# A change to a kernel

A Trainium2 kernel in raw Bass for eight cores. Each change is traced through the code before it is run; then its result is given, and at the end why.

## The inputs

From the reference program:

~~~python
D_MODEL = 1024
BATCH = 8
SEQ = 2048
DEPTH = 1
DEC_BATCH = 128
DEC_SEQ = 1
GLA_HEADS = 4
GLA_DK = 128
GLA_DV = 256
GLA_RANK = 16
GLA_TAU = 16.0
HGRN_HEADS = 8
HGRN_EXPAND = 128
HGRN_DV = 128
CHUNK = 64
DEEPNORM_ALPHA = (2.0 * DEPTH) ** 0.25
DEEPNORM_BETA = (8.0 * DEPTH) ** -0.25
NORM_EPS = 1e-5
GLA_K = GLA_HEADS * GLA_DK
GLA_V = GLA_HEADS * GLA_DV
HGRN_K = HGRN_HEADS * HGRN_EXPAND
HGRN_V = HGRN_HEADS * HGRN_DV
SPLITS = (GLA_K, GLA_K, GLA_V, GLA_V, GLA_RANK, HGRN_K, HGRN_K, HGRN_V, HGRN_V, D_MODEL, D_MODEL)
IN_DIM = int(sum(SPLITS))
SPLIT_POINTS = [int(s) for s in np.cumsum(SPLITS)[:-1]]
def setup_inputs(seed: int = 0) -> dict:
    key = jax.random.key(seed)
    ks = jax.random.split(key, 16)
    f32 = jnp.float32
    nrm = lambda k, shape, s: (jax.random.normal(k, shape, f32) * s)
    return {
        "x_prompt": nrm(ks[0], (BATCH, SEQ, D_MODEL), 1.0),
        "x_sample": nrm(ks[1], (DEC_BATCH, DEC_SEQ, D_MODEL), 1.0),
        "state_gla": nrm(ks[2], (DEPTH, DEC_BATCH, GLA_HEADS, GLA_DK, GLA_DV), 1.0),
        "state_hgrn": nrm(ks[3], (DEPTH, DEC_BATCH, HGRN_HEADS, HGRN_EXPAND, HGRN_DV), 0.5),
        "w_in": nrm(ks[4], (DEPTH, D_MODEL, IN_DIM), D_MODEL ** -0.5),
        "w_gate_lr": nrm(ks[5], (DEPTH, GLA_RANK, GLA_K), GLA_RANK ** -0.5),
        "b_gate_lr": nrm(ks[6], (DEPTH, GLA_K), 0.1),
        "gla_norm_g": 1.0 + nrm(ks[7], (DEPTH, GLA_HEADS, GLA_DV), 0.02),
        "w_br_gla": nrm(ks[8], (DEPTH, GLA_V, D_MODEL), DEEPNORM_BETA * GLA_V ** -0.5),
        "hgrn_lb_param": nrm(ks[9], (DEPTH + 1, HGRN_K), 0.1),
        "hgrn_norm_g": 1.0 + nrm(ks[10], (DEPTH, HGRN_HEADS, HGRN_DV), 0.02),
        "w_br_hgrn": nrm(ks[11], (DEPTH, HGRN_V, D_MODEL), DEEPNORM_BETA * HGRN_V ** -0.5),
        "w_out": nrm(ks[12], (DEPTH, D_MODEL, D_MODEL), DEEPNORM_BETA * D_MODEL ** -0.5),
        "ln_g": 1.0 + nrm(ks[13], (DEPTH, D_MODEL), 0.02),
        "ln_b": nrm(ks[14], (DEPTH, D_MODEL), 0.02),
    }
~~~

## The kernel

This version passes the check below. Parts that the changes do not touch are left out, as marked.

~~~python
import numpy as np
import concourse.bass as bass
import concourse.mybir as mybir
from concourse.bass_utils import run_bass_kernel_spmd
F32 = mybir.dt.float32
BF16 = mybir.dt.bfloat16
AF = mybir.ActivationFunctionType
ALU = mybir.AluOpType
NCORES = 8
D = 1024
T = 2048
NS = 16
TT = T + NS
NBLK = 4
BLK = 512
GA_OFF = 3072
HQ_OFF = 3088
HF_OFF = HQ_OFF + 1024
HI_OFF = HQ_OFF + 2048
HR_OFF = HQ_OFF + 3072
MGA_OFF = HQ_OFF + 4096
MGB_OFF = MGA_OFF + 1024
ALPHA = 2.0 ** 0.25
EPS = 1e-5
QSC = 128.0 ** -0.5
class Sig:
    def __init__(self, nc, name, known):
        self.s = nc.alloc_semaphore(name)
        self.n = 0
        self.events = {}
        self.known = known.get(name)
    def up(self, *tag, by=1):
        self.n += by
        self.events[tag] = self.n
        return by
    def at(self, *tag):
        return 1 if self.known is None else self.known[tag]
# ... lines 38 to 51 left out
    def i(self, h):
        return self.s % 2 if self.gla else h
    def vs(self, h):
        return slice(0, 256) if self.gla else slice(h * 128, (h + 1) * 128)
class SBAlloc:
    def __init__(self, nc):
        self.nc = nc
        self.cur = (nc.sbuf_base + 63) // 64 * 64
        self.top = nc.sbuf_top
    def alloc(self, name, shape, dtype):
        size = 2 if dtype == BF16 else 4
        for s in shape[1:]:
            size *= s
        size = (size + 63) // 64 * 64
        assert self.cur + size <= self.top, (name, self.cur, size, self.top)
        t = self.nc.alloc_sbuf_tensor_at(name, list(shape), dtype, offset=self.cur)
        self.cur += size
        return t
def build_program(known):
    nc = bass.Bass("TRN2", target_bir_lowering=False)
    dt_in = lambda n, s: nc.dram_tensor(n, list(s), F32, kind="ExternalInput").ap()
    dt_out = lambda n, s: nc.dram_tensor(n, list(s), F32, kind="ExternalOutput").ap()
# ... lines 74 to 91 left out
    R = nc.alloc_psum_tensor("R", [128, 2048], F32)
    O = nc.alloc_psum_tensor("O", [128, 1024], F32)
    X = nc.alloc_psum_tensor("X", [128, 1024], F32)
    sb = SBAlloc(nc)
# ... lines 96 to 99 left out
    ident_b = sb.alloc("identb", [128, 128], BF16)
    U4 = sb.alloc("U4", [128, 4, 128], BF16)
# ... lines 102 to 128 left out
    region2 = sb.cur
    sq = [sb.alloc(f"sq{i}", [128, 512], F32) for i in range(2)]
    g = [sb.alloc(f"g{i}", [128, 512], F32) for i in range(2)]
    region3 = sb.cur
    sb.cur = region
    wga = sb.alloc("wga", [128, 8, 16], BF16)
    wlr = sb.alloc("wlr", [16, 512], BF16)
    gaT = sb.alloc("gaT", [16, TT], BF16)
    assert sb.cur <= region2 + 4096
    sb.cur = region3
    Eb = [sb.alloc(f"Eb{i}", [128, 4, 128], F32) for i in range(2)]
    keT = [sb.alloc(f"keT{i}", [128, 4, 128], BF16) for i in range(2)]
    QI = [sb.alloc(f"QI{i}", [128, 4, 256], BF16) for i in range(2)]
    ATb = [sb.alloc(f"ATb{i}", [128, 4, 128], BF16) for i in range(2)]
    kd = [sb.alloc(f"kd{i}", [128, 4, 128], BF16) for i in range(2)]
    vbf = [sb.alloc(f"vbf{i}", [128, 4, 256], BF16) for i in range(2)]
    G = [sb.alloc(f"G{i}", [128, 2, 512], F32) for i in range(2)]
    P = sb.alloc("P", [128, 4, 256], F32)
    Sbf = [sb.alloc(f"Sbf{i}", [128, 4, 256], BF16) for i in range(2)]
    sqr = sb.alloc("sqr", [128, 2, 512], BF16)
    rst = sb.alloc("rst", [128, 2, 512], F32)
    EbL = [[sb.alloc(f"EbL{i}{h}", [128, 4], F32) for h in range(2)] for i in range(4)]
    fin = sb.alloc("fin", [128, 256], F32)
    S0 = [sb.alloc(f"S0{i}", [128, 4, 256], F32) for i in range(2)]
    S0b = sb.alloc("S0b", [128, 4, 256], BF16)
# ... lines 154 to 156 left out
    sb.cur = region
# ... lines 158 to 171 left out
    sb.cur = (nc.sbuf_base + 63) // 64 * 64 + 8 * TT * 2 + 16 * TT * 2
    xt = [sb.alloc(f"xt{i}", [128, D], F32) for i in range(8)]
    sigs = {}
    def sig(name):
        sigs[name] = Sig(nc, name, known)
        return sigs[name]
    steps = [Step(s) for s in range(32)]
    NSTEP = 32
    ntile = T // 128 + 1
    tb = [0, 413, 826, 1239, 1652, TT]
    items = [(dc, b) for dc in range(2) for b in range(3)] + [(0, 3), (1, 3), (0, 4), (1, 4)]
    items += [(dc, b) for dc in range(2, 8) for b in range(5)]
    last_of = [max(k for k, it in enumerate(items) if it[0] == dc) for dc in range(8)]
    ld_c = sig("ld_c")
    ld_lbp, ld_wga, ld_wlr, ld_gc = sig("ld_lbp"), sig("ld_wga"), sig("ld_wlr"), sig("ld_gc")
    ld_x = [sig(f"ld_x{b}") for b in range(5)]
    ld_w = [[sig(f"ld_w{i}_{j}") for j in range(4)] for i in range(2)]
    ld_S0 = [sig(f"ld_S0{i}") for i in range(2)]
    st_S0 = [sig(f"st_S0{i}") for i in range(2)]
    ld_kr, ld_vr = sig("ld_kr"), sig("ld_vr")
    st_fin = sig("st_fin")
    ld_fw = [sig(f"ld_fw{i}") for i in range(4)]
    ld_wo, ld_lng, ld_lnb = sig("ld_wo"), sig("ld_lng"), sig("ld_lnb")
    ld_xt = [sig(f"ld_xt{i}") for i in range(8)]
    st_y = [sig(f"st_y{i}") for i in range(8)]
    const_pool, const_dve, lb_act = sig("const_pool"), sig("const_dve"), sig("lb_act")
    fill_done, mm1_done, u_done = sig("fill_done"), sig("mm1_done"), sig("u_done")
    o_done, ssq_done, smp_done = sig("o_done"), sig("ssq_done"), sig("smp_done")
    f1_done, f2_done = sig("f1_done"), sig("f2_done")
    ga_act, silu_act, gate_act = sig("ga_act"), sig("silu_act"), sig("gate_act")
    sq_act, rstd_act, s_act = sig("sq_act"), sig("rstd_act"), sig("s_act")
    th_act, norm_act, warm_act = sig("th_act"), sig("norm_act"), sig("warm_act")
    mask_dve, kd_dve, st_dve = sig("mask_dve"), sig("kd_dve"), sig("st_dve")
    v_dve, scan_dve, ke_dve = sig("v_dve"), sig("scan_dve"), sig("ke_dve")
    qe_dve, on_dve, s_dve = sig("qe_dve"), sig("on_dve"), sig("s_dve")
    s0_dve, so_dve, son_dve = sig("s0_dve"), sig("so_dve"), sig("son_dve")
    mrg_dve, z_dve, ln_dve = sig("mrg_dve"), sig("z_dve"), sig("ln_dve")
    ebl_pool, qe_pool, conv_pool = sig("ebl_pool"), sig("qe_pool"), sig("conv_pool")
    t1_pool, s0b_pool, fin_pool = sig("t1_pool"), sig("s0b_pool"), sig("fin_pool")
    mt_pool, y_pool = sig("mt_pool"), sig("y_pool")
    ring = []
    bank_of = {}
    def group_step(k):
        return 4 * (k // 4) + 2 + k % 4
    def sp_program(e):
        e.dma_start(out=negb[:], in_=bgl_d).then_inc(ld_c.s, ld_c.up(by=16))
        e.dma_start(out=lbp[:], in_=lbp_d).then_inc(ld_lbp.s, ld_lbp.up(by=16))
        e.dma_start(out=gcol[:], in_=ng_d).then_inc(ld_gc.s, ld_gc.up(by=16))
        e.wait_ge(fill_done.s, fill_done.at("v", 0, 0))
        for k in range(2):
            sp_load(e, k)
        sp_rows(e, 0)
        for k in range(32):
            sl = k % 2
            e.wait_ge(s0_dve.s, s0_dve.at(k, 3))
            e.dma_start(out=s1_d[k // 4, :, 4 * (k % 4):4 * (k % 4) + 4, :], in_=S0[sl][:]).then_inc(
                st_S0[sl].s, st_S0[sl].up(k, by=16))
            if k + 1 < 32:
                sp_rows(e, k + 1)
            if k % 4 == 2:
                u = k // 4
                e.wait_ge(fin_pool.s, fin_pool.at(u, 0 if u < 4 else 1))
                e.dma_start(out=pf_d[u], in_=fin[:]).then_inc(st_fin.s, st_fin.up(u, by=16))
            if k + 2 < 32:
                e.wait_ge(st_S0[sl].s, st_S0[sl].at(k))
                e.wait_ge(s0b_pool.s, s0b_pool.at(k))
                sp_load(e, k + 2)
        e.wait_ge(st_fin.s, st_fin.at(7))
        for i in range(2):
            e.wait_ge(st_S0[i].s, st_S0[i].at(30 + i))
        e.wait_ge(son_dve.s, son_dve.at(7, 1))
        e.wait_ge(smp_done.s, smp_done.at("ro", 31))
        e.wait_ge(on_dve.s, on_dve.at(31, 1))
        e.dma_start(out=lng[:], in_=lng_d).then_inc(ld_lng.s, ld_lng.up(by=16))
        e.dma_start(out=lnb[:], in_=lnb_d).then_inc(ld_lnb.s, ld_lnb.up(by=16))
        e.wait_ge(f1_done.s, f1_done.at(last_of[5], 3))
        for ti in range(4):
            sp_x(e, ti)
        e.wait_ge(f1_done.s, f1_done.at(len(items) - 1, 3))
        for ti in range(4, 7):
            sp_x(e, ti)
        for ti in range(ntile):
            if ti + 7 < ntile:
                sp_x(e, ti + 7)
            r0 = ti * 128
            m = min(128, TT - r0)
            e.wait_ge(y_pool.s, y_pool.at(ti))
            e.dma_start(out=y_d[r0:r0 + m, :], in_=xt[ti % 8][0:m, :]).then_inc(
                st_y[ti % 8].s, st_y[ti % 8].up(ti, by=16))
        for i in range(8):
            e.wait_ge(st_y[i].s, st_y[i].at(ntile - 1 - (ntile - 1 - i) % 8))
    def sp_load(e, k):
        e.dma_start(out=S0[k % 2][:], in_=s0_d[k // 4, :, 4 * (k % 4):4 * (k % 4) + 4, :]).then_inc(
            ld_S0[k % 2].s, ld_S0[k % 2].up(k, by=16))
    def sp_rows(e, k):
        u, r = k // 4, 4 * (k % 4)
        p = u % 2
        nk = 128 if u < 4 else 256
        if k > 0:
            e.wait_ge(smp_done.s, smp_done.at("out", k - 1, 1))
        e.wait_ge(s_dve.s, s_dve.at("kt", u))
        e.dma_start(out=krow[:, :, 0:nk], in_=s_kt[p][r:r + 4, 0:nk]).then_inc(ld_kr.s, ld_kr.up(k, by=16))
        e.dma_start(out=vrow[:], in_=s_v[p][r:r + 4, :]).then_inc(ld_vr.s, ld_vr.up(k, by=16))
    def sp_x(e, ti):
        r0 = ti * 128
        m = min(128, TT - r0)
        if ti >= 8:
            e.wait_ge(st_y[ti % 8].s, st_y[ti % 8].at(ti - 8))
        e.dma_start(out=xt[ti % 8][0:m, :], in_=xtok_d[r0:r0 + m, :]).then_inc(
            ld_xt[ti % 8].s, ld_xt[ti % 8].up(ti, by=16))
    def pool_program(e):
        e.dma_start(out=wga[:].rearrange("p c t -> p (c t)"), in_=wga_d).then_inc(ld_wga.s, ld_wga.up(by=16))
        e.dma_start(out=wlr[:], in_=wlr_d).then_inc(ld_wlr.s, ld_wlr.up(by=16))
        e.dma_start(out=xT[:, :, 0:BLK], in_=xb_d[0].rearrange("p (c t) -> p c t", c=8)).then_inc(
            ld_x[0].s, ld_x[0].up(by=16))
# ... lines 287 to 293 left out
        e.memset(ident_f[:], 1.0).then_inc(const_pool.s, const_pool.up("i1"))
        e.memset(U4[:], 1.0).then_inc(const_pool.s, const_pool.up("u1"))
        e.memset(msk[:], 1.0).then_inc(const_pool.s, const_pool.up("m1"))
        e.memset(ones_g[:], 1.0 / 256.0).then_inc(const_pool.s, const_pool.up("og"))
# ... lines 298 to 302 left out
        e.affine_select(out=U4[:], in_=U4[:], pattern=[[0, 4], [1, 128]], compare_op=ALU.is_ge, fill=0.0,
                        base=0, channel_multiplier=-1).then_inc(const_pool.s, const_pool.up("U4"))
        e.wait_ge(const_pool.s, const_pool.at("m1"))
        e.memset(msk[:, :, 0:1], 0.0).then_inc(const_pool.s, const_pool.up("msk"))
        pool_ebl(e, steps[0], 0)
        for s in range(NSTEP + 1):
# ... lines 309 to 327 left out
                if s + 1 < 16:
                    pool_ebl(e, steps[s + 1], 0)
                pool_samples(e, s)
            elif st is not None:
                pool_samples(e, s)
                for h in range(2):
                    pool_ebl(e, st, h)
                    e.wait_ge(gate_act.s, gate_act.at(s, h, "E"))
                    if p is not None and s > 16:
                        e.wait_ge(o_done.s, o_done.at(s - 1, h))
                    elif s == 16:
                        e.wait_ge(o_done.s, o_done.at(s - 1, 1))
                    e.tensor_tensor(QI[h][:, :, 0:128], sq[h][:].rearrange("p (c t) -> p c t", t=128), Eb[h][:],
                                    op=ALU.mult).then_inc(qe_pool.s, qe_pool.up(s, h))
            else:
                pool_copy(e, 30)
            if p is not None and st is not None:
                pool_t1(e, p)
        for k, (dc, b) in enumerate(items):
            t0, n = tb[b], tb[b + 1] - tb[b]
            if k == 2:
                pool_copy(e, 31)
                pool_t1(e, steps[31])
                e.wait_ge(on_dve.s, on_dve.at(31, 1))
            e.wait_ge(mrg_dve.s, mrg_dve.at(k, 1))
# ... lines 353 to 370 left out
    def pool_t1(e, p):
        for j in range(2):
            e.wait_ge(rstd_act.s, rstd_act.at(p.s, "r"))
            e.tensor_tensor(G[p.w2][:, j, :], G[p.w2][:, j, :], rst[:, 0 if p.gla else j, :], op=ALU.mult).then_inc(
                t1_pool.s, t1_pool.up(p.s, j))
    def pool_weights(e, u, j):
        src = wg_d[u] if u < 4 else wh_d[u - 4]
        e.dma_start(out=wu[u % 2][:, j * 2048:(j + 1) * 2048], in_=src[:, j * 2048:(j + 1) * 2048]).then_inc(
            ld_w[u % 2][j].s, ld_w[u % 2][j].up(u, by=16))
    def pool_fw(e, dc):
        i = dc % 4
        e.dma_start(out=wu[i // 2][:, (i % 2) * 4096:(i % 2 + 1) * 4096], in_=fw_d[dc]).then_inc(
            ld_fw[i].s, ld_fw[i].up(dc, by=16))
    def pool_ebl(e, st, h):
        e.wait_ge(gate_act.s, gate_act.at(st.s, h, "E"))
        e.tensor_copy(EbL[st.s % 4][h][:], Eb[st.i(h)][:, :, 127]).then_inc(ebl_pool.s, ebl_pool.up(st.s, h))
    def pool_conv(e, p, h):
        ebl = EbL[p.s % 4][h]
        e.wait_ge(ebl_pool.s, ebl_pool.at(p.s, h))
        e.wait_ge(st_dve.s, st_dve.at(p.s, h, 3))
        for j in (range(2) if p.gla else (h,)):
            vs = slice(j * 128, (j + 1) * 128)
            e.tensor_tensor(Sbf[p.w2][:, :, vs], P[:, :, vs], ebl[:].unsqueeze(2).broadcast_to([128, 4, 128]),
                            op=ALU.mult).then_inc(conv_pool.s, conv_pool.up(p.s, j))
        if p.b == 3:
            vs = p.vs(h)
            if p.u > 0:
                e.wait_ge(st_fin.s, st_fin.at(p.u - 1))
            e.tensor_tensor(fin[:, vs], P[:, 3, vs], ebl[:, 3:4].broadcast_to([128, p.dv]), op=ALU.mult).then_inc(
                fin_pool.s, fin_pool.up(p.u, h))
    def pool_samples(e, s):
        for k in range(32):
            if group_step(k) == s:
                pool_copy(e, k)
    def pool_copy(e, k):
        e.wait_ge(s0_dve.s, s0_dve.at(k, 3))
        if k > 0:
            e.wait_ge(smp_done.s, smp_done.at("ro", k - 1))
        e.tensor_copy(S0b[:], S0[k % 2][:]).then_inc(s0b_pool.s, s0b_pool.up(k))
    def pe_bank(e, key, reader, *tag):
        n = len(ring)
        if n >= 4:
            before, before_tag = ring[n - 4]
            e.wait_ge(before.s, before.at(*before_tag))
        ring.append((reader, tag))
        bank_of[key] = R[:, n % 4 * 512:(n % 4 + 1) * 512]
        return bank_of[key]
    def pe_pair(e, key, reader, *tag):
        if len(ring) % 2:
            ring.append(ring[-4])
        n = len(ring)
        for i in range(2):
            if n >= 4:
                before, before_tag = ring[n - 4 + i]
                e.wait_ge(before.s, before.at(*before_tag))
        ring.extend([(reader, tag)] * 2)
        bank_of[key] = R[:, n % 4 * 512:(n % 4 + 2) * 512].rearrange("p (c t) -> p c t", t=256)
        return bank_of[key]
    def pe_program(e):
        e.wait_ge(ld_x[0].s, ld_x[0].at())
        e.wait_ge(ld_wga.s, ld_wga.at())
        pe_ga(e, 0)
        e.wait_ge(ld_wlr.s, ld_wlr.at())
        pe_a(e, steps[0])
        e.wait_ge(const_pool.s, const_pool.at("oh"))
        e.wait_ge(const_dve.s, const_dve.at("qi", 1))
        for s in range(NSTEP):
            st = steps[s]
            p = steps[s - 1] if s > 0 else None
            if st.gla:
                pe_gla(e, st, p)
            else:
                pe_hgrn(e, st, p)
        pe_merge(e)
        pe_final(e)
    def pe_gla(e, st, p):
        s = st.s
        pe_fm(e, st, "q", 0)
# ... lines 449 to 499 left out
    def pe_ga(e, b):
        n = BLK if b < 4 else NS
        bank = pe_bank(e, ("ga", b), ga_act, b)
        for c in range(8):
            mm = e.matmul(bank[0:16, 0:n], lhsT=wga[:, c, :], rhs=xT[:, c, b * BLK:b * BLK + n], start=(c == 0),
                          stop=(c == 7))
        mm.then_inc(fill_done.s, fill_done.up("ga", b))
    def pe_a(e, st):
        bank = pe_bank(e, ("a", st.s), gate_act, st.s, 0, "x")
        e.wait_ge(ga_act.s, ga_act.at(st.b))
        e.matmul(bank, lhsT=wlr[:, st.u * 128:(st.u + 1) * 128], rhs=gaT[:, st.t0:st.t0 + BLK], start=True,
                 stop=True).then_inc(fill_done.s, fill_done.up("a", st.s))
    def pe_wait_weights(e, st, base):
        if st.b == 0:
            e.wait_ge(ld_w[st.slot][base // 2048].s, ld_w[st.slot][base // 2048].at(st.u))
    def pe_fm(e, st, name, h):
# ... lines 516 to 527 left out
        bank = pe_bank(e, (name, st.s, h), reader, *tag)
        for c in range(8):
            col = base + c * width + h * 128
            mm = e.matmul(bank, lhsT=wu[st.slot][:, col:col + 128], rhs=xT[:, c, st.t0:st.t0 + BLK], start=(c == 0),
                          stop=(c == 7))
        mm.then_inc(fill_done.s, fill_done.up(name, st.s, h))
    def pe_v(e, st, i):
        if i == 0:
            pe_wait_weights(e, st, st.wv)
        bank = pe_bank(e, ("v", st.s, i), v_dve, st.s, i)
        for j in range(2):
            for c in range(8):
                t0 = st.t0 + (2 * i + j) * 128
                mm = e.matmul(bank[:, j * 256:(j + 1) * 256], lhsT=xT[:, c, t0:t0 + 128],
                              rhs=wu[st.slot][:, st.wv + c * 256:st.wv + (c + 1) * 256], start=(c == 0), stop=(c == 7))
        mm.then_inc(fill_done.s, fill_done.up("v", st.s, i))
    def pe_mm1(e, p, h):
        i = p.i(h)
        e.wait_ge(ke_dve.s, ke_dve.at(p.s, h))
        if p.gla:
            e.wait_ge(qe_dve.s, qe_dve.at(p.s, 0))
        else:
            e.wait_ge(qe_pool.s, qe_pool.at(p.s, h))
        bank = pe_pair(e, ("m", p.s, h), kd_dve, p.s, h)
        for c in range(4):
            mm = e.matmul(bank[:, c, :], lhsT=keT[i][:, c, :], rhs=QI[i][:, c, :], start=True, stop=True)
        mm.then_inc(mm1_done.s, mm1_done.up(p.s, h))
    def pe_update(e, p, h):
        i = p.i(h)
        vs = p.vs(h)
        e.wait_ge(kd_dve.s, kd_dve.at(p.s, h))
        if h == 0:
            e.wait_ge(v_dve.s, v_dve.at(p.s, 1))
            if p.s > 0:
                e.wait_ge(rstd_act.s, rstd_act.at(p.s - 1, "ln"))
        for c in range(4):
            x0 = c * 256 if p.gla else h * 512 + c * 128
            e.matmul(X[:, x0:x0 + p.dv], lhsT=kd[i][:, c, :], rhs=vbf[p.w2][:, c, vs], start=True, stop=True).then_inc(
                u_done.s, u_done.up(p.s, h, c))
    def pe_output(e, p, h):
        i = p.i(h)
        e.wait_ge(mask_dve.s, mask_dve.at(p.s, h))
        for j in (range(2) if p.gla else (h,)):
            e.wait_ge(conv_pool.s, conv_pool.at(p.s, j))
            if p.s > 0:
                e.wait_ge(on_dve.s, on_dve.at(p.s - 1, j))
            for c in range(4):
                out = O[:, j * 512 + c * 128:j * 512 + (c + 1) * 128]
                first = p.b == 0 and c == 0
                mm = e.matmul(out, lhsT=vbf[p.w2][:, c, j * 128:(j + 1) * 128], rhs=ATb[i][:, c, :], start=True,
                              stop=first)
                if not first:
                    prev = Sbf[1 - p.w2][:, 3, j * 128:(j + 1) * 128] if c == 0 else Sbf[p.w2][:, c - 1,
                                                                                               j * 128:(j + 1) * 128]
                    mm = e.matmul(out, lhsT=prev, rhs=QI[i][:, c, 0:128], start=False, stop=True)
            mm.then_inc(o_done.s, o_done.up(p.s, j))
    def pe_ssq(e, p):
        e.wait_ge(sq_act.s, sq_act.at(p.s, 0))
        if p.gla:
            e.matmul(X[:, 0:512], lhsT=ones_g[:], rhs=sqr[:, 0, :], start=True, stop=False)
            mm = e.matmul(X[:, 0:512], lhsT=ones_g[:], rhs=sqr[:, 1, :], start=False, stop=True)
        else:
            e.matmul(X[:, 0:512], lhsT=ones_h[:], rhs=sqr[:, 0, :], start=True, stop=True)
            e.wait_ge(sq_act.s, sq_act.at(p.s, 1))
            mm = e.matmul(X[:, 512:1024], lhsT=ones_h[:], rhs=sqr[:, 1, :], start=True, stop=True)
        mm.then_inc(ssq_done.s, ssq_done.up(p.s))
    def pe_early(e, s):
        for k in range(32):
            if group_step(k) == s - 1:
                pe_readout(e, k)
    def pe_mid(e, s):
        st = steps[s]
        for k in range(32):
            if group_step(k) == s:
                pe_outer(e, k)
        if st.b == 0:
            pe_sample(e, st.u)
    def pe_late(e, s):
        if s % 4 == 1:
            pe_keys(e, s // 4)
        if s % 4 == 2 and s >= 6:
            pe_sample_ssq(e, (s - 6) // 4)
    def pe_sample(e, u):
        st = steps[4 * u]
        bank = pe_bank(e, ("smp", u), s_dve, "v", u)
# ... lines 613 to 630 left out
        for c in range(8):
            mm = e.matmul(bank[0:NS, 256:512], lhsT=xT[:, c, T:TT], rhs=w[:, st.wv + c * 256:st.wv + (c + 1) * 256],
                          start=(c == 0), stop=(c == 7))
        mm.then_inc(smp_done.s, smp_done.up("p", u))
    def pe_keys(e, u):
        p = u % 2
        e.wait_ge(s_dve.s, s_dve.at("kb", u))
        bank = pe_bank(e, ("kt", u), s_dve, "kt", u)
        for h in range(1 if u < 4 else 2):
            mm = e.matmul(bank[0:NS, h * 128:(h + 1) * 128], lhsT=s_kb[p][:, h, :], rhs=ident_b[:], start=True,
                          stop=True)
        mm.then_inc(smp_done.s, smp_done.up("kt", u))
    def pe_outer(e, k):
        u = k // 4
        e.wait_ge(ld_kr.s, ld_kr.at(k))
        e.wait_ge(ld_vr.s, ld_vr.at(k))
        for i in range(2):
            bank = pe_bank(e, ("out", k, i), s0_dve, k, 2 * i + 1)
            for j in range(2):
# ... lines 650 to 653 left out
                else:
                    for h in range(2):
                        hs = slice(h * 128, (h + 1) * 128)
                        mm = e.matmul(bank[:, j * 256 + h * 128:j * 256 + (h + 1) * 128], lhsT=krow[:, n, hs],
                                      rhs=vrow[:, n, hs], start=True, stop=True)
            mm.then_inc(smp_done.s, smp_done.up("out", k, i))
    def pe_readout(e, k):
        u = k // 4
        p = u % 2
        e.wait_ge(s0b_pool.s, s0b_pool.at(k))
        bank = pe_bank(e, ("ro", k), so_dve, k)
        for n in range(4):
            for j in range(2):
                q = 4 * (k % 4) + n
                mm = e.matmul(bank[:, j * 4 + n:j * 4 + n + 1], lhsT=S0b[:, n, j * 128:(j + 1) * 128],
                              rhs=s_qb[p][:, 0 if u < 4 else j, q:q + 1], start=True, stop=True)
        mm.then_inc(smp_done.s, smp_done.up("ro", k))
    def pe_sample_ssq(e, u):
        e.wait_ge(s_act.s, s_act.at("sq", u))
        bank = pe_bank(e, ("ssq", u), s_act, "ln", u)
        if u < 4:
            e.matmul(bank[:, 0:NS], lhsT=ones_g[:], rhs=s_sq[:, 0, :], start=True, stop=False)
            mm = e.matmul(bank[:, 0:NS], lhsT=ones_g[:], rhs=s_sq[:, 1, :], start=False, stop=True)
        else:
            mm = e.matmul(bank[:, 0:2 * NS], lhsT=ones_h[:], rhs=s_sq[:].rearrange("p j t -> p (j t)"), start=True,
                          stop=True)
        mm.then_inc(smp_done.s, smp_done.up("ssq", u))
    def pe_merge(e):
        p = steps[31]
        for k, (dc, b) in enumerate(items):
# ... lines 684 to 686 left out
            for i in range(4):
# ... lines 688 to 714 left out
                for c in range(8):
# ... lines 716 to 719 left out
                    mm = e.matmul(bank[:, 0:n], lhsT=w[:, w0 + c * 128:w0 + (c + 1) * 128], rhs=rhs, start=(c == 0),
                                  stop=(c == 7))
                mm.then_inc(f1_done.s, f1_done.up(k, i))
    def pe_final(e):
        e.wait_ge(ld_wo.s, ld_wo.at())
        for ti in range(ntile):
# ... lines 726 to 731 left out
            for hh in range(2):
                for c in range(8):
                    mm = e.matmul(bank[0:m, hh * 512:(hh + 1) * 512], lhsT=mT[:, c, r0:r0 + m],
                                  rhs=wo[:, c, hh * 512:(hh + 1) * 512], start=(c == 0), stop=(c == 7))
            mm.then_inc(f2_done.s, f2_done.up(ti))
    def act_program(e):
        e.wait_ge(const_dve.s, const_dve.at("lbdiff"))
        e.activation(out=c0[:], in_=c2[:], func=AF.Tanh, scale=0.5).then_inc(lb_act.s, lb_act.up("th"))
        e.wait_ge(const_dve.s, const_dve.at("lb"))
# ... lines 741 to 800 left out
        for ti in range(ntile):
# ... lines 802 to 807 left out
            e.activation(out=sqj[0:m, :], in_=x[0:m, :], func=AF.Square, bias=nm[ti % 4][0:m, :],
                         accum_out=vs2[ti % 4][0:m, :]).then_inc(norm_act.s, norm_act.up(ti, "sq"))
            e.wait_ge(norm_act.s, norm_act.at(ti, "sq"))
            e.activation(out=r[0:m, 0:1], in_=vs2[ti % 4][0:m, :], func=AF.Ln, scale=1.0 / D,
                         bias=eps2[0:m, :]).then_inc(norm_act.s, norm_act.up(ti, "ln"))
# ... lines 813 to 818 left out
    def act_normed(e, ti):
        m = min(128, TT - ti * 128)
        x, r = xt[ti % 8], rs2[ti % 4]
        e.wait_ge(ln_dve.s, ln_dve.at(ti, "shift"))
        e.activation(out=x[0:m, :], in_=x[0:m, :], func=AF.Identity, scale=r[0:m, 0:1], bias=r[0:m, 1:2]).then_inc(
            norm_act.s, norm_act.up(ti, "x"))
    def act_ga(e, b):
        t0, n = (b * BLK, BLK) if b < 4 else (T, NS)
        e.wait_ge(fill_done.s, fill_done.at("ga", b))
        e.activation(out=gaT[:, t0:t0 + n], in_=bank_of["ga", b][0:16, 0:n], func=AF.Copy).then_inc(
            ga_act.s, ga_act.up(b))
    def act_silu_r(e, st, j):
        e.wait_ge(fill_done.s, fill_done.at("r", st.s, j))
        if st.s >= 2:
            e.wait_ge(on_dve.s, on_dve.at(st.s - 2, j))
        e.activation(out=G[st.w2][:, j, :], in_=bank_of["r", st.s, j], func=AF.Silu).then_inc(
            silu_act.s, silu_act.up(st.s, "r", j))
    def act_gla_gate(e, st):
# ... lines 837 to 839 left out
        if s >= 2:
            e.wait_ge(ke_dve.s, ke_dve.at(s - 2, 0))
        e.activation(out=g[i][:], in_=bank_of["a", s], func=AF.Exp, scale=-1.0, bias=negb[:, st.u:st.u + 1]).then_inc(
            gate_act.s, gate_act.up(s, 0, "x"))
        e.wait_ge(gate_act.s, gate_act.at(s, 0, "x"))
# ... lines 845 to 853 left out
    def act_squares(e, p):
        e.wait_ge(o_done.s, o_done.at(p.s, 1))
        e.activation(out=sqr[:].rearrange("p j t -> p (j t)"), in_=O[:], func=AF.Square).then_inc(
            sq_act.s, sq_act.up(p.s, 0))
    def act_square(e, p, h):
        e.wait_ge(o_done.s, o_done.at(p.s, h))
        e.activation(out=sqr[:, h, :], in_=O[:, h * 512:(h + 1) * 512], func=AF.Square).then_inc(
            sq_act.s, sq_act.up(p.s, h))
    def act_rstd(e, p):
        n = 512 if p.gla else 1024
        r = rst[:].rearrange("p j t -> p (j t)")[:, 0:n]
        e.wait_ge(ssq_done.s, ssq_done.at(p.s))
        if p.s > 0:
            e.wait_ge(t1_pool.s, t1_pool.at(p.s - 1, 1))
        e.activation(out=r, in_=X[:, 0:n], func=AF.Ln, scale=1.0, bias=eps_t[:]).then_inc(
            rstd_act.s, rstd_act.up(p.s, "ln"))
        e.wait_ge(rstd_act.s, rstd_act.at(p.s, "ln"))
        e.activation(out=r, in_=r, func=AF.Exp, scale=-0.5).then_inc(rstd_act.s, rstd_act.up(p.s, "r"))
# ... lines 872 to 885 left out
    def act_sample_square(e, u):
        e.wait_ge(so_dve.s, so_dve.at(4 * u + 3))
        e.activation(out=s_sq[:], in_=so[u % 2][:], func=AF.Square).then_inc(s_act.s, s_act.up("sq", u))
    def act_sample_second(e, s):
        if s % 4 == 1:
# ... lines 891 to 912 left out
    def act_sample_rstd(e, u):
        n = 1 if u < 4 else 2
        e.wait_ge(smp_done.s, smp_done.at("ssq", u))
        if u > 0:
            e.wait_ge(s_dve.s, s_dve.at("t", u - 1))
        e.activation(out=s_rs[:, 0:n, :].rearrange("p j t -> p (j t)"), in_=bank_of["ssq", u][:, 0:n * NS],
                     func=AF.Ln, scale=1.0, bias=eps_t[:]).then_inc(s_act.s, s_act.up("ln", u))
        e.wait_ge(s_act.s, s_act.at("ln", u))
        e.activation(out=s_rs[:, 0:n, :], in_=s_rs[:, 0:n, :], func=AF.Exp, scale=-0.5).then_inc(
            s_act.s, s_act.up("r", u))
    def act_merge(e):
        p = steps[31]
        e.wait_ge(ke_dve.s, ke_dve.at(31, 1))
        e.wait_ge(qe_pool.s, qe_pool.at(31, 1))
        for k, (dc, b) in enumerate(items):
# ... lines 928 to 944 left out
    def dve_program(e):
        e.memset(eps_t[:], EPS).then_inc(const_dve.s, const_dve.up("eps"))
        e.memset(one_t[:], 1.0).then_inc(const_dve.s, const_dve.up("one"))
        e.memset(eps2[:], EPS / (ALPHA * ALPHA)).then_inc(const_dve.s, const_dve.up("eps2"))
        e.wait_ge(ld_c.s, ld_c.at())
        e.tensor_scalar(negb[:], negb[:], -1.0, None, op0=ALU.mult).then_inc(const_dve.s, const_dve.up("negb"))
        e.wait_ge(ld_lbp.s, ld_lbp.at())
        e.tensor_tensor(c2[:], lbp[:, 0:8], lbp[:, 8:16], op=ALU.subtract).then_inc(
            const_dve.s, const_dve.up("lbdiff"))
        e.wait_ge(lb_act.s, lb_act.at("th"))
        e.tensor_scalar(c1[:], c0[:], -0.25, 0.25, op0=ALU.mult, op1=ALU.add).then_inc(
            const_dve.s, const_dve.up("c1"))
        e.tensor_scalar(nc1[:], c0[:], 0.25, -0.25, op0=ALU.mult, op1=ALU.add).then_inc(
            const_dve.s, const_dve.up("nc1"))
        e.tensor_scalar(c2[:], c0[:], 0.25, 0.75, op0=ALU.mult, op1=ALU.add).then_inc(
            const_dve.s, const_dve.up("lb"))
        e.wait_ge(const_pool.s, const_pool.at("ident"))
        e.tensor_copy(ident_b[:], ident_f[:]).then_inc(const_dve.s, const_dve.up("identb"))
        e.wait_ge(const_dve.s, const_dve.at("identb"))
        for i in range(2):
            e.tensor_copy(QI[i][:, :, 128:256], ident_b[:].unsqueeze(1).broadcast_to([128, 4, 128])).then_inc(
                const_dve.s, const_dve.up("qi", i))
        e.wait_ge(const_pool.s, const_pool.at("msk"))
        e.wait_ge(ld_gc.s, ld_gc.at())
        dve_scan(e, steps[0], 0)
        for s in range(NSTEP):
            st = steps[s]
            p = steps[s - 1] if s > 0 else None
            pp = steps[s - 2] if s > 1 else None
            if st.gla:
                dve_gla_query(e, st)
            if p is not None:
                dve_masked(e, p, 0)
            if st.gla:
# ... lines 979 to 994 left out
            else:
# ... lines 996 to 999 left out
                for h in range(p.nh):
                    dve_state(e, p, h)
                dve_on(e, pp, 1)
                dve_mid(e, s)
                dve_small(e, s)
                dve_scan(e, st, 0)
                dve_v(e, st, 0)
                dve_scan(e, st, 1)
                dve_late(e, s)
                dve_v(e, st, 1)
                for h in range(2):
                    e.wait_ge(gate_act.s, gate_act.at(s, h, "I"))
                    e.scalar_tensor_tensor(keT[h][:].rearrange("p c t -> p (c t)"), th[h][:], 1.0, g[h][:], op0=ALU.add,
                                           op1=ALU.mult).then_inc(ke_dve.s, ke_dve.up(s, h))
            if s % 4 == 2 and s >= 6:
                dve_sample_on(e, (s - 6) // 4)
        dve_merge(e)
        dve_final(e)
    def dve_gla_query(e, st):
        s, i = st.s, st.i(0)
        e.wait_ge(fill_done.s, fill_done.at("q", s, 0))
        e.wait_ge(gate_act.s, gate_act.at(s, 0, "E"))
        e.scalar_tensor_tensor(QI[i][:, :, 0:128], bank_of["q", s, 0].rearrange("p (c t) -> p c t", t=128), QSC,
                               Eb[i][:], op0=ALU.mult, op1=ALU.mult).then_inc(qe_dve.s, qe_dve.up(s, 0))
    def dve_gla_key(e, st):
        s, i = st.s, st.i(0)
        e.wait_ge(fill_done.s, fill_done.at("k", s, 0))
        e.wait_ge(gate_act.s, gate_act.at(s, 0, "I"))
        e.tensor_tensor(keT[i][:].rearrange("p c t -> p (c t)"), bank_of["k", s, 0], g[i][:], op=ALU.mult).then_inc(
            ke_dve.s, ke_dve.up(s, 0))
    def dve_masked(e, p, h):
        i = p.i(h)
        e.wait_ge(mm1_done.s, mm1_done.at(p.s, h))
        m = bank_of["m", p.s, h]
        e.tensor_tensor(ATb[i][:], m[:, :, 0:128], U4[:], op=ALU.mult).then_inc(mask_dve.s, mask_dve.up(p.s, h))
        e.tensor_copy(kd[i][:], m[:, :, 128:256]).then_inc(kd_dve.s, kd_dve.up(p.s, h))
    def dve_state(e, p, h):
        vs = p.vs(h)
        e.wait_ge(ebl_pool.s, ebl_pool.at(p.s, h))
        for c in range(4):
            x0 = c * 256 if p.gla else h * 512 + c * 128
            add = X[:, x0:x0 + p.dv]
            e.wait_ge(u_done.s, u_done.at(p.s, h, c // 2 * 2 + 1 if p.gla else 3))
            if c == 0 and p.b == 0:
                e.tensor_copy(P[:, 0, vs], add).then_inc(st_dve.s, st_dve.up(p.s, h, 0))
                continue
            if c > 0:
                e.wait_ge(st_dve.s, st_dve.at(p.s, h, c - 1))
                decay = EbL[p.s % 4][h][:, c - 1:c]
            else:
                e.wait_ge(st_dve.s, st_dve.at(p.s - 1, h, 3))
                decay = EbL[(p.s - 1) % 4][h][:, 3:4]
            e.scalar_tensor_tensor(P[:, c, vs], P[:, (c + 3) % 4, vs], decay, add, op0=ALU.mult,
                                   op1=ALU.add).then_inc(st_dve.s, st_dve.up(p.s, h, c))
    def dve_scan(e, st, h):
        i = st.i(h)
        e.wait_ge(gate_act.s, gate_act.at(st.s, h, "ln"))
        e.tensor_tensor_scan(g[i][:], msk[:].rearrange("p c t -> p (c t)"), g[i][:], 0.0, op0=ALU.mult,
                             op1=ALU.add).then_inc(scan_dve.s, scan_dve.up(st.s, h))
    def dve_v(e, st, i):
        e.wait_ge(fill_done.s, fill_done.at("v", st.s, i))
        e.tensor_copy(vbf[st.w2][:, 2 * i:2 * i + 2, :].rearrange("p c t -> p (c t)"),
                      bank_of["v", st.s, i]).then_inc(v_dve.s, v_dve.up(st.s, i))
    def dve_on(e, p, j):
        vc = p.vc0 + j
        e.wait_ge(t1_pool.s, t1_pool.at(p.s, j))
        e.scalar_tensor_tensor(onT[:, vc, p.t0:p.t0 + BLK], O[:, j * 512:(j + 1) * 512], gcol[:, vc:vc + 1],
                               G[p.w2][:, j, :], op0=ALU.mult, op1=ALU.mult).then_inc(on_dve.s, on_dve.up(p.s, j))
    def dve_early(e, s):
        for k in range(32):
            if group_step(k) == s - 1:
                dve_readout(e, k)
    def dve_mid(e, s):
        for k in range(32):
            if group_step(k) == s:
                dve_update(e, k)
        if s % 4 == 0:
            u = s // 4
            raw = sraw[u % 2]
            n = 80 if u < 4 else 96
            e.wait_ge(smp_done.s, smp_done.at("p", u))
            e.tensor_copy(raw[:, 0:n], bank_of["smp", u][:, 0:n]).then_inc(s_dve.s, s_dve.up("raw", u))
            e.tensor_copy(s_v[u % 2][:], bank_of["smp", u][0:NS, 256:512]).then_inc(s_dve.s, s_dve.up("v", u))
    def dve_small(e, s):
        if s % 4 != 1:
# ... lines 1085 to 1087 left out
        if u < 4:
            e.wait_ge(s_dve.s, s_dve.at("raw", u))
            e.tensor_scalar(qb[:, 0, :], raw[:, 48:64], QSC, None, op0=ALU.mult).then_inc(
                s_dve.s, s_dve.up("qb", u))
            e.tensor_copy(kb[:, 0, :], raw[:, 64:80]).then_inc(s_dve.s, s_dve.up("kb", u))
        else:
            e.wait_ge(s_act.s, s_act.at("silu", u))
            e.tensor_copy(qb[:].rearrange("p j t -> p (j t)"), raw[:, 32:64]).then_inc(s_dve.s, s_dve.up("qb", u))
            for h in range(2):
                hd = 2 * (u - 4) + h
                e.tensor_scalar(kb[:, h, :], raw[:, h * NS:(h + 1) * NS], c1[:, hd:hd + 1], c1[:, hd:hd + 1],
                                op0=ALU.mult, op1=ALU.add).then_inc(
                    s_dve.s, s_dve.up("kb", u) if h == 1 else s_dve.up("kb0", u))
    def dve_late(e, s):
        if s % 4 != 1:
            return
        u = s // 4
        nk = 128 if u < 4 else 256
        e.wait_ge(smp_done.s, smp_done.at("kt", u))
        e.tensor_copy(s_kt[u % 2][:, 0:nk], bank_of["kt", u][0:NS, 0:nk]).then_inc(s_dve.s, s_dve.up("kt", u))
    def dve_update(e, k):
        u = k // 4
        S = S0[k % 2]
# ... lines 1111 to 1125 left out
    def dve_readout(e, k):
        u = k // 4
        r = 4 * (k % 4)
        e.wait_ge(smp_done.s, smp_done.at("ro", k))
        e.tensor_copy(so[u % 2][:, :, r:r + 4],
                      bank_of["ro", k][:, 0:8].rearrange("p (j n) -> p j n", n=4)).then_inc(so_dve.s, so_dve.up(k))
    def dve_sample_on(e, u):
        raw, o = sraw[u % 2], so[u % 2]
# ... lines 1134 to 1138 left out
        for j in range(2):
            sl = slice(r0 + j * NS, r0 + (j + 1) * NS)
            e.tensor_tensor(s_t[:, j, :], raw[:, sl], s_rs[:, 0 if u < 4 else j, :], op=ALU.mult).then_inc(
                s_dve.s, s_dve.up("t", u) if j == 1 else s_dve.up("t0", u))
        e.wait_ge(s_dve.s, s_dve.at("t", u))
        for j in range(2):
            e.scalar_tensor_tensor(onT[:, vc0 + j, T:TT], o[:, j, :], gcol[:, vc0 + j:vc0 + j + 1], s_t[:, j, :],
                                   op0=ALU.mult, op1=ALU.mult).then_inc(son_dve.s, son_dve.up(u, j))
    def dve_merge(e):
        p = steps[31]
# ... lines 1149 to 1155 left out
        for k, (dc, b) in enumerate(items):
# ... lines 1157 to 1170 left out
            e.scalar_tensor_tensor(m1[k % 2][:, 0:n], tha[k % 2][:, 0:n], 1.0, bank_of["mg", k, 2][:, 0:n], op0=ALU.add,
                                   op1=ALU.mult).then_inc(mrg_dve.s, mrg_dve.up(k, 0))
            e.wait_ge(f1_done.s, f1_done.at(k, 3))
            e.wait_ge(th_act.s, th_act.at(k, 1))
            e.scalar_tensor_tensor(thb[k % 2][:, 0:n], thb[k % 2][:, 0:n], 1.0, bank_of["mg", k, 3][:, 0:n], op0=ALU.add,
                                   op1=ALU.mult).then_inc(mrg_dve.s, mrg_dve.up(k, 1))
    def dve_final(e):
        e.wait_ge(ld_lng.s, ld_lng.at())
        for ti in range(ntile):
# ... lines 1180 to 1186 left out
            e.wait_ge(z_dve.s, z_dve.at(ti))
            e.tensor_scalar(nm[q][0:m, :], zs[q][0:m, :], -1.0 / D, None, op0=ALU.mult).then_inc(
                ln_dve.s, ln_dve.up(ti, "mean"))
            if ti > 1:
# ... lines 1191 to 1196 left out
    def dve_shift(e, ti):
        m = min(128, TT - ti * 128)
        r = rs2[ti % 4]
        e.wait_ge(norm_act.s, norm_act.at(ti, "rstd"))
        e.tensor_tensor(r[0:m, 1:2], nm[ti % 4][0:m, :], r[0:m, 0:1], op=ALU.mult).then_inc(
            ln_dve.s, ln_dve.up(ti, "shift"))
    def dve_scaled(e, ti):
        m = min(128, TT - ti * 128)
        x = xt[ti % 8]
        e.wait_ge(norm_act.s, norm_act.at(ti, "x"))
        e.tensor_tensor(x[0:m, :], x[0:m, :], lng[0:m, :], op=ALU.mult).then_inc(ln_dve.s, ln_dve.up(ti, "g"))
    with nc.Block() as block:
        @block.tensor
        def _(e):
            pe_program(e)
        @block.sync
        def _(e):
            sp_program(e)
        @block.gpsimd
        def _(e):
            pool_program(e)
        @block.scalar
        def _(e):
            act_program(e)
        @block.vector
        def _(e):
            dve_program(e)
    return nc, {name: s.events for name, s in sigs.items()}
def build_nc():
    _, known = build_program({})
    return build_program(known)[0]
_NC_CACHE = {}
# ... lines 1229 to 1237 left out
    def part(w, lo, n):
        return w[:, lo:lo + n].reshape(8, 128, n).transpose(1, 0, 2).reshape(128, 8 * n)
# ... lines 1240 to 1283 left out
~~~

## The check

Each version is built for the chip and then run in the instruction-level simulator with its race detector on. The run must end, and the outputs must be finite and agree with the reference within bounds. A version can fail by a data race, a semaphore race, a deadlock, NaN or inf, wrong values, a read of memory that it has not written, or a refusal by the build. The simulator fills memory that was never written with NaN and refuses most reads of bytes that still belong to an earlier tile.

## Change 1, to the kernel above

~~~diff
--- before.py
+++ after.py
@@ -138,7 +138,7 @@
     sb.cur = region3
     Eb = [sb.alloc(f"Eb{i}", [128, 4, 128], F32) for i in range(2)]
     keT = [sb.alloc(f"keT{i}", [128, 4, 128], BF16) for i in range(2)]
-    QI = [sb.alloc(f"QI{i}", [128, 4, 256], BF16) for i in range(2)]
+    QI = [sb.alloc(f"QI{i}", [128, 4, 128], BF16) for i in range(2)]
     ATb = [sb.alloc(f"ATb{i}", [128, 4, 128], BF16) for i in range(2)]
     kd = [sb.alloc(f"kd{i}", [128, 4, 128], BF16) for i in range(2)]
     vbf = [sb.alloc(f"vbf{i}", [128, 4, 256], BF16) for i in range(2)]
@@ -190,6 +190,7 @@
     st_S0 = [sig(f"st_S0{i}") for i in range(2)]
     ld_kr, ld_vr = sig("ld_kr"), sig("ld_vr")
     st_fin = sig("st_fin")
+    kd_dma = [sig(f"kd_dma{i}") for i in range(2)]
     ld_fw = [sig(f"ld_fw{i}") for i in range(4)]
     ld_wo, ld_lng, ld_lnb = sig("ld_wo"), sig("ld_lng"), sig("ld_lnb")
     ld_xt = [sig(f"ld_xt{i}") for i in range(8)]
@@ -201,7 +202,7 @@
     ga_act, silu_act, gate_act = sig("ga_act"), sig("silu_act"), sig("gate_act")
     sq_act, rstd_act, s_act = sig("sq_act"), sig("rstd_act"), sig("s_act")
     th_act, norm_act, warm_act = sig("th_act"), sig("norm_act"), sig("warm_act")
-    mask_dve, kd_dve, st_dve = sig("mask_dve"), sig("kd_dve"), sig("st_dve")
+    mask_dve, st_dve = sig("mask_dve"), sig("st_dve")
     v_dve, scan_dve, ke_dve = sig("v_dve"), sig("scan_dve"), sig("ke_dve")
     qe_dve, on_dve, s_dve = sig("qe_dve"), sig("on_dve"), sig("s_dve")
     s0_dve, so_dve, son_dve = sig("s0_dve"), sig("so_dve"), sig("son_dve")
@@ -221,7 +222,12 @@
         for k in range(2):
             sp_load(e, k)
         sp_rows(e, 0)
-        for k in range(32):
+        for s in range(34):
+            if s < 16:
+                sp_keys(e, steps[s], 0)
+            k = s - 2
+            if k < 0:
+                continue
             sl = k % 2
             e.wait_ge(s0_dve.s, s0_dve.at(k, 3))
             e.dma_start(out=s1_d[k // 4, :, 4 * (k % 4):4 * (k % 4) + 4, :], in_=S0[sl][:]).then_inc(
@@ -236,6 +242,9 @@
                 e.wait_ge(st_S0[sl].s, st_S0[sl].at(k))
                 e.wait_ge(s0b_pool.s, s0b_pool.at(k))
                 sp_load(e, k + 2)
+            if 16 <= s < 32:
+                for h in range(2):
+                    sp_keys(e, steps[s], h)
         e.wait_ge(st_fin.s, st_fin.at(7))
         for i in range(2):
             e.wait_ge(st_S0[i].s, st_S0[i].at(30 + i))
@@ -260,6 +269,18 @@
                 st_y[ti % 8].s, st_y[ti % 8].up(ti, by=16))
         for i in range(8):
             e.wait_ge(st_y[i].s, st_y[i].at(ntile - 1 - (ntile - 1 - i) % 8))
+    def sp_keys(e, st, h):
+        s, i = st.s, st.i(h)
+        e.wait_ge(ke_dve.s, ke_dve.at(s, h))
+        last = s - 2 if s < 17 else s - 1
+        if last >= 0 and s < 17 and not (s == 16 and h == 1):
+            e.wait_ge(u_done.s, u_done.at(last, 0, 3))
+        elif s == 16:
+            e.wait_ge(u_done.s, u_done.at(15, 0, 3))
+        elif s > 16:
+            e.wait_ge(u_done.s, u_done.at(last, h, 3))
+        e.dma_start_transpose(out=kd[i][:], in_=keT[i][:].rearrange("p c t -> p (c t)")).then_inc(
+            kd_dma[i].s, kd_dma[i].up(s, h, by=16))
     def sp_load(e, k):
         e.dma_start(out=S0[k % 2][:], in_=s0_d[k // 4, :, 4 * (k % 4):4 * (k % 4) + 4, :]).then_inc(
             ld_S0[k % 2].s, ld_S0[k % 2].up(k, by=16))
@@ -337,7 +358,7 @@
                         e.wait_ge(o_done.s, o_done.at(s - 1, h))
                     elif s == 16:
                         e.wait_ge(o_done.s, o_done.at(s - 1, 1))
-                    e.tensor_tensor(QI[h][:, :, 0:128], sq[h][:].rearrange("p (c t) -> p c t", t=128), Eb[h][:],
+                    e.tensor_tensor(QI[h][:], sq[h][:].rearrange("p (c t) -> p c t", t=128), Eb[h][:],
                                     op=ALU.mult).then_inc(qe_pool.s, qe_pool.up(s, h))
             else:
                 pool_copy(e, 30)
@@ -415,17 +436,6 @@
         ring.append((reader, tag))
         bank_of[key] = R[:, n % 4 * 512:(n % 4 + 1) * 512]
         return bank_of[key]
-    def pe_pair(e, key, reader, *tag):
-        if len(ring) % 2:
-            ring.append(ring[-4])
-        n = len(ring)
-        for i in range(2):
-            if n >= 4:
-                before, before_tag = ring[n - 4 + i]
-                e.wait_ge(before.s, before.at(*before_tag))
-        ring.extend([(reader, tag)] * 2)
-        bank_of[key] = R[:, n % 4 * 512:(n % 4 + 2) * 512].rearrange("p (c t) -> p c t", t=256)
-        return bank_of[key]
     def pe_program(e):
         e.wait_ge(ld_x[0].s, ld_x[0].at())
         e.wait_ge(ld_wga.s, ld_wga.at())
@@ -433,7 +443,7 @@
         e.wait_ge(ld_wlr.s, ld_wlr.at())
         pe_a(e, steps[0])
         e.wait_ge(const_pool.s, const_pool.at("oh"))
-        e.wait_ge(const_dve.s, const_dve.at("qi", 1))
+        e.wait_ge(const_dve.s, const_dve.at("identb"))
         for s in range(NSTEP):
             st = steps[s]
             p = steps[s - 1] if s > 0 else None
@@ -548,14 +558,15 @@
             e.wait_ge(qe_dve.s, qe_dve.at(p.s, 0))
         else:
             e.wait_ge(qe_pool.s, qe_pool.at(p.s, h))
-        bank = pe_pair(e, ("m", p.s, h), kd_dve, p.s, h)
+        bank = pe_bank(e, ("m", p.s, h), mask_dve, p.s, h)
         for c in range(4):
-            mm = e.matmul(bank[:, c, :], lhsT=keT[i][:, c, :], rhs=QI[i][:, c, :], start=True, stop=True)
+            mm = e.matmul(bank[:, c * 128:(c + 1) * 128], lhsT=keT[i][:, c, :], rhs=QI[i][:, c, :], start=True,
+                          stop=True)
         mm.then_inc(mm1_done.s, mm1_done.up(p.s, h))
     def pe_update(e, p, h):
         i = p.i(h)
         vs = p.vs(h)
-        e.wait_ge(kd_dve.s, kd_dve.at(p.s, h))
+        e.wait_ge(kd_dma[i].s, kd_dma[i].at(p.s, h))
         if h == 0:
             e.wait_ge(v_dve.s, v_dve.at(p.s, 1))
             if p.s > 0:
@@ -579,7 +590,7 @@
                 if not first:
                     prev = Sbf[1 - p.w2][:, 3, j * 128:(j + 1) * 128] if c == 0 else Sbf[p.w2][:, c - 1,
                                                                                                j * 128:(j + 1) * 128]
-                    mm = e.matmul(out, lhsT=prev, rhs=QI[i][:, c, 0:128], start=False, stop=True)
+                    mm = e.matmul(out, lhsT=prev, rhs=QI[i][:, c, :], start=False, stop=True)
             mm.then_inc(o_done.s, o_done.up(p.s, j))
     def pe_ssq(e, p):
         e.wait_ge(sq_act.s, sq_act.at(p.s, 0))
@@ -960,10 +971,6 @@
             const_dve.s, const_dve.up("lb"))
         e.wait_ge(const_pool.s, const_pool.at("ident"))
         e.tensor_copy(ident_b[:], ident_f[:]).then_inc(const_dve.s, const_dve.up("identb"))
-        e.wait_ge(const_dve.s, const_dve.at("identb"))
-        for i in range(2):
-            e.tensor_copy(QI[i][:, :, 128:256], ident_b[:].unsqueeze(1).broadcast_to([128, 4, 128])).then_inc(
-                const_dve.s, const_dve.up("qi", i))
         e.wait_ge(const_pool.s, const_pool.at("msk"))
         e.wait_ge(ld_gc.s, ld_gc.at())
         dve_scan(e, steps[0], 0)
@@ -1009,6 +1016,10 @@
                 dve_v(e, st, 1)
                 for h in range(2):
                     e.wait_ge(gate_act.s, gate_act.at(s, h, "I"))
+                    if s > 16:
+                        e.wait_ge(kd_dma[h].s, kd_dma[h].at(s - 1, h))
+                    else:
+                        e.wait_ge(kd_dma[h].s, kd_dma[h].at(14 + h, 0))
                     e.scalar_tensor_tensor(keT[h][:].rearrange("p c t -> p (c t)"), th[h][:], 1.0, g[h][:], op0=ALU.add,
                                            op1=ALU.mult).then_inc(ke_dve.s, ke_dve.up(s, h))
             if s % 4 == 2 and s >= 6:
@@ -1019,20 +1030,21 @@
         s, i = st.s, st.i(0)
         e.wait_ge(fill_done.s, fill_done.at("q", s, 0))
         e.wait_ge(gate_act.s, gate_act.at(s, 0, "E"))
-        e.scalar_tensor_tensor(QI[i][:, :, 0:128], bank_of["q", s, 0].rearrange("p (c t) -> p c t", t=128), QSC,
+        e.scalar_tensor_tensor(QI[i][:], bank_of["q", s, 0].rearrange("p (c t) -> p c t", t=128), QSC,
                                Eb[i][:], op0=ALU.mult, op1=ALU.mult).then_inc(qe_dve.s, qe_dve.up(s, 0))
     def dve_gla_key(e, st):
         s, i = st.s, st.i(0)
         e.wait_ge(fill_done.s, fill_done.at("k", s, 0))
         e.wait_ge(gate_act.s, gate_act.at(s, 0, "I"))
+        if s >= 2:
+            e.wait_ge(kd_dma[i].s, kd_dma[i].at(s - 2, 0))
         e.tensor_tensor(keT[i][:].rearrange("p c t -> p (c t)"), bank_of["k", s, 0], g[i][:], op=ALU.mult).then_inc(
             ke_dve.s, ke_dve.up(s, 0))
     def dve_masked(e, p, h):
         i = p.i(h)
         e.wait_ge(mm1_done.s, mm1_done.at(p.s, h))
-        m = bank_of["m", p.s, h]
-        e.tensor_tensor(ATb[i][:], m[:, :, 0:128], U4[:], op=ALU.mult).then_inc(mask_dve.s, mask_dve.up(p.s, h))
-        e.tensor_copy(kd[i][:], m[:, :, 128:256]).then_inc(kd_dve.s, kd_dve.up(p.s, h))
+        m = bank_of["m", p.s, h].rearrange("p (c t) -> p c t", t=128)
+        e.tensor_tensor(ATb[i][:], m, U4[:], op=ALU.mult).then_inc(mask_dve.s, mask_dve.up(p.s, h))
     def dve_state(e, p, h):
         vs = p.vs(h)
         e.wait_ge(ebl_pool.s, ebl_pool.at(p.s, h))
~~~

### Trace

1. The hunks, in order:
- `QI[i]` shrinks from [128,4,256] to [128,4,128] bf16, so the identity half is gone.
- Semaphores `kd_dma0` and `kd_dma1` are added and `kd_dve` is removed.
- The SP loop runs `s` in 0..33 with `k = s - 2`. `sp_keys` comes at the head of the iteration for s < 16 and at its tail for 16 ≤ s < 32.
- `sp_keys` is a new DMA transpose `keT[i]` -> `kd[i]`, behind waits on `ke_dve` and `u_done`.
- The Pool write of `QI` covers the whole tile.
- `pe_pair` is removed. `pe_mm1` takes one R bank through `pe_bank` with reader `mask_dve`.
- PE's start wait moves from `("qi", 1)` to `("identb")`.
- `pe_update` waits on `kd_dma[i]`.
- `pe_output` uses `QI[i][:, c, :]`.
- DVE loses the identity fills and the `kd` copy, and gains waits on `kd_dma` before it writes `keT`.

2. Space and shapes. SBUF shrinks by 2 × 4 × 128 × 2 = 2048 bytes per partition. One mm1 block is 4 × 128 fp32 = 2048 bytes, exactly one bank, and each matmul has its own 128 columns with `start=True`. A `start` clears only written-bits of the bank, and no column accumulates afterwards, so the product stands. `dve_masked` views the bank as [128,4,128], which matches `ATb` and `U4`. It closes.

3. Is the transpose legal and does it place data correctly? `keT` viewed flat is [128 dk, 512] bf16 in SBUF. `kd[i]` is [128 t, 4 c, 128 dk]. The Trainium skill allows a DMA transpose from SP, to SBUF, for 2-byte dtypes, with partitions a multiple of 16 and 32-byte alignment. Allocations are 64-byte aligned. Row c·128+t of the transpose landing at `kd[t, c, :]` is the layout `pe_update` needs. How the builder spreads the 512 rows over the 3-D output is not printed, so this stays a small open risk. All transposes go out from SP, hence one stream.

4. `kd` write after read. For s = 5, `last = 3`, and slot 1 was last read by update(3); the wait `u_done.at(3, 0, 3)` covers it. For s = 16: h = 0 has last = 14 on slot 0, and h = 1 takes the `elif` with step 15 on slot 1. For s = 17, last = 16 with the same h. For s = 31, last = 30. The `u_done` increment sits on the matmul, so the reads are over.

5. `keT` write after the DMA read. GLA s = 5 waits `kd_dma[1].at(3, 0)`. HGRN s = 16 waits `at(14 + h, 0)`, which gives slot 0 from step 14 and slot 1 from step 15. s = 17 waits `at(16, h)`. PE's mm1 read of `keT` is covered because `dve_masked` waits `mm1_done` on DVE before the next overwrite. Closed by these lines.

6. Could one wait on `kd_dma[i]` be met by mixed increments? Transpose s on slot 0 needs `u_done` of the slot's last update, which needs the previous full 16 seen by PE. DVE's wait for the same value precedes the `ke_dve` increment that releases the next transpose. One transpose per semaphore is in flight, so this holds.

7. The ring. `mm1` now takes one entry instead of two plus padding. The reader of a reused bank is `mask_dve`, whose increment is on the only read of that bank. Four entries back is now an older event in program order. No tighter wait arises here.

8. The removed waits. `("qi", 1)` followed `identb` on DVE. PE's remaining use of `ident_b` in `pe_keys` is covered by the new wait. `pe_update` had waited on `kd_dve`, which came from DVE right after `mm1_done`. It now depends on SP's progress, so SP's order must be walked.

9. SP order in the middle. At s = 8, k = 6: SP waits `ke_dve(8)` and `u_done(6)`, transposes, waits `s0_dve(6, 3)`, and stores. It then runs `sp_rows(7)`, which needs `smp_done("out", 6, 1)`, the `fin` store of u = 1 (`fin_pool(1, 0)`, from the state of step 7), and `s0b_pool(6)`. `group_step(k) = k + 2`, so all sample events are from step 8. `kd` of step 8 is needed only by `pe_update` in step 9, and kd(7) was issued in the previous iteration. No cycle there. At s = 20 the transposes come at the tail, after events of step 20, and are needed in step 21. At s = 31 they precede k = 30 and 31. These close.

10. SP order at the start. SP runs:
`e.wait_ge(fill_done.s, fill_done.at("v", 0, 0))`, two `sp_load`, `sp_rows(e, 0)`, and only then `for s in range(34)` with `sp_keys(e, steps[0], 0)`.
What does `sp_rows(e, 0)` wait on? k = 0 skips the `out` wait, but `e.wait_ge(s_dve.s, s_dve.at("kt", 0))` remains. That tag is raised in `dve_late`, which returns `if s % 4 != 1`, so u = 0 is raised at DVE step s = 1. It waits `smp_done("kt", 0)` from `pe_keys(e, 0)`, called in `pe_late(1)`, which waits `s_dve("kb", 0)` from `dve_small(1)`.

11. What does step 1 need before that? In step 1, p = step 0, and PE's `pe_update(p, 0)` waits `kd_dma[0].at(0, 0)`. SP issues that transpose only after `sp_rows(0)` has passed. Before the change this wait was `kd_dve(0, 0)`, raised by `dve_masked` at the start of DVE step 1, so SP could sit in `sp_rows(0)` harmlessly.
Cycle: SP waits `kt 0` -> DVE `dve_late(1)` / PE `pe_late(1)` -> whatever stands ahead of them -> `pe_update(0)` or `dve_state(0)` -> `kd_dma(0, 0)` -> SP.
It closes if PE places `pe_update(p)` before `pe_late`, or if DVE places `dve_state(p)` before `dve_small` or `dve_late`. Either one suffices, because both queues issue in order and block at the wait.

12. Do the printed lines settle that order? `pe_gla` after its first `pe_fm` and the GLA branch of `dve_program` (979-994) are left out. The printed HGRN branch has `dve_state` for every h, then `dve_on`, `dve_mid`, `dve_small`, `dve_scan(0)`, `dve_v(0)`, `dve_scan(1)`, `dve_late`, `dve_v(1)`. So state comes first and late sits between the two v copies. If GLA follows the same order, `dve_state(0)` waits `u_done(0, 0, 1)` while `dve_late(1)` stands behind it, and the cycle is closed. An escape needs both the PE and the DVE queue to put the late work ahead of update and state.

13. The other engines during such a stall: Pool's `pool_conv(0)` waits `st_dve(0, 0, 3)`, and ACT soon lacks `o_done(0)`. Neither can raise `kt 0`.

14. Weighing: slot reuse, semaphores, banks and shapes close. The leading fault is the transpose of step 0 queued on SP behind `sp_rows(e, 0)`, whose own condition comes late in step 1, while step 1's update needs that transpose. It does not depend on timing if the unseen GLA order resembles the printed HGRN order. Layout of the transpose output is a distant second. The forecast is a hang in step 1, with the unseen order as the main doubt.

Verdict before the run: it deadlocks (chance of passing: 21 in 100).

### Result

The version deadlocked.

~~~text
DeadlockException: Deadlock detected!
simulate(): machine quiescent with 5 timeline(s) still parked — deadlock:
  Core 0: PE waits for SP, SP waits for DVE, DVE waits for PE.
  Core 0: PE is stuck at I-350 (EventSemaphore, just before kernel.py:576): kd_dma0 (Sem125) is 0 and must be >= 16. SP I-7105 (DmaTransposeAnt, kernel.py:282) would add 16, but comes 4 instructions after I-7101, where SP is stuck; 23 more instructions would add to it.
  Core 0: SP is stuck at I-7101 (EventSemaphore, just before kernel.py:294): s_dve (Sem177) is 2 and must be >= 5. DVE I-9964 (TensorScalarPtr, kernel.py:1102) would add 1, but comes 14 instructions after I-9950, where DVE is stuck; 57 more instructions would add to it.
  Core 0: DVE is stuck at I-9950 (EventSemaphore, just before kernel.py:1056): u_done (Sem155) is 0 and must be >= 2. PE I-352 (Matmult, kernel.py:576) would add 1, but comes 2 instructions after I-350, where PE is stuck; 191 more instructions would add to it.
  Core 0: PL is stuck at I-7649 (EventSemaphore, just before kernel.py:414): st_dve (Sem171) is 0 and must be >= 4. DVE I-9951 (TensorCopy, kernel.py:1056) would add 1, but comes 1 instruction after I-9950, where DVE is stuck; 191 more instructions would add to it.
  Core 0: ACT is stuck at I-8457 (EventSemaphore, just before kernel.py:845): fill_done (Sem153) is 14 and must be >= 15. PE I-364 (Matmult, kernel.py:541) would add 1, but comes 14 instructions after I-350, where PE is stuck; 230 more instructions would add to it.
~~~

## Trying a fix

Steps 10 and 11 found it: PE lacks transpose 0 (`kd_dma0` 0 of 16, line 576), SP sits in `sp_rows(e, 0)` (`s_dve` 2 of 5, line 294), and DVE's `dve_state` lacks `u_done` (0 of 2, line 1056). Row load 0 must follow the first transposes.

~~~diff
--- before.py
+++ after.py
@@ -222,8 +222,9 @@
         for k in range(2):
             sp_load(e, k)
-        sp_rows(e, 0)
         for s in range(34):
             if s < 16:
                 sp_keys(e, steps[s], 0)
+            if s == 1:
+                sp_rows(e, 0)
             k = s - 2
             if k < 0:
~~~

Transposes 0 and 1 need nothing from the row loads, and `pe_outer(0)` first needs rows 0 in step 2, so the circle opens. Later row loads follow the transpose that their step needs. The counts stay. The open risks are the transpose's 3-D layout, the unseen merge tiles that may lie over `keT`, `kd` or the shifted buffers, and a left-out line of `pe_final` that may rely on the old bank parity. Chance of passing: 66 in 100.

The patched version passed the check.

The run confirms that the wait circle is gone and that the transposes, counts and buffers pass the check; no chip ran it. The patch cures the fault and keeps the whole change. "Row load 0 must follow the first transposes" asks too much: only transpose 0 has to go first, since step 2 is the first to use transpose 1. The doubts about merge tiles and `pe_final` were guesses at left-out lines, and the check raised none.

## Why change 1 failed

A wait in an in-order queue may stand ahead of a producer only if its own condition does not need that producer's work. The rule comes from the code's waits. Before the change the `kd` copy ran on DVE, right after the mask product, so SP's early wait in `sp_rows(e, 0)` held back nothing that step 1 needed. A chip would hang too (not run): the code's waits form the cycle, and the Trainium skill's hang guide names unsatisfiable semaphore waits as a usual cause.

The trace in hindsight. The forecast was right, and steps 10 and 11 decided it. Step 12 inferred the left-out GLA order of DVE from the HGRN branch; the message confirms that late work stands behind `dve_state` there, with the `qb` increment behind DVE's parked wait. Step 13's "ACT soon lacks `o_done(0)`" is false: ACT is parked on `fill_done`, which PE would raise further on in its own queue. The layout doubt of step 3 is settled for the simulator, since the patched version keeps the transpose and its values pass.

To carry over. When a producer moves to another engine's in-order queue, list every wait already ahead of it there, and check that none needs work that itself waits for the moved producer's result, directly or by standing behind such a wait in another queue.
